# A change to a kernel

A Trainium2 kernel in raw Bass. Each change is traced through the code before it is run; then its result is given, and at the end why.

## The inputs

From the reference program:

~~~python
D_MODEL = 1024
BATCH = 1
SEQ = 512
DEPTH = 2
GRID_W = 64
CTX_LEN = 256
CONV_W = 1024
CONV_K = 3
N_HEADS = 8
N_KV_HEADS = 2
HEAD_DIM = 128
GROUP = N_HEADS // N_KV_HEADS
Q_BLOCK = 128
ROPE_THETA = 10000.0
ROPE_AXIS_DIM = HEAD_DIM // 2
ROPE_PAIRS = ROPE_AXIS_DIM // 2
ATTN_SCALE = HEAD_DIM ** -0.5
GLA_HEADS = 4
GLA_DK = D_MODEL // 2
GLA_DV = D_MODEL
GLA_DKH = GLA_DK // GLA_HEADS
GLA_DVH = GLA_DV // GLA_HEADS
GLA_RANK = 16
GLA_TAU = 16.0
GLA_CHUNK = 64
N_BRANCH = 3
EPS = 1e-6
IN_SPLITS = (CONV_W, CONV_W, CONV_W, CONV_W,
             N_HEADS * HEAD_DIM, N_KV_HEADS * HEAD_DIM, N_KV_HEADS * HEAD_DIM,
             N_HEADS * HEAD_DIM,
             GLA_DK, GLA_DK, GLA_DV, GLA_RANK, GLA_RANK, GLA_DV,
             N_BRANCH * D_MODEL)
IN_WIDTH = sum(IN_SPLITS)
DEPTH_2 = 1
HEAD_DIM_2 = 64
A_HEADS = 4
A_VDIM = 2 * HEAD_DIM_2
B_HEADS = 8
B_KV_HEADS = 2
B_WINDOW = 128
C_HEADS = 8
C_KV_HEADS = 2
CMP_BLOCK = 32
CMP_STRIDE = 16
CMP_HIDDEN = 256
def setup_inputs(seed=0):
    out = dict(first_inputs(seed))
    for name, value in second_inputs(seed + 1).items():
        if name != "x":
            out[name + "_2"] = value
    return out
def setup_inputs(seed=0):
    import zlib
    import numpy as np
    out = dict(_drawn_inputs(seed))
    spreads = {}
    factors = {'g_post': 3.087,
     'q_norm_g': 8.0,
     'k_norm_g': 8.0,
     'b_decay_fwd': 8.0,
     'b_decay_bwd': 8.0,
     'gla_norm_g': 7.551,
     'b_gate': 8.0,
     'sinks_2': 50.693,
     'qk_gain_2': 3.066,
     'diff_subln_2': 4.12}
    for name, (base, spread) in spreads.items():
        noise = np.random.default_rng([zlib.crc32(name.encode()), seed]).standard_normal(out[name].shape)
        drawn = base * np.exp(spread * noise) if base else spread * noise
        out[name] = __import__('jax').numpy.asarray(drawn.astype(out[name].dtype))
    for name, factor in factors.items():
        out[name] = (out[name] * factor).astype(out[name].dtype)
    return out
~~~

## The kernel

This version passes the check below. Parts that the changes do not touch are left out, as marked.

~~~python
from contextlib import ExitStack, contextmanager
import numpy as np
import concourse.bass as bass
from concourse import mybir
F32 = mybir.dt.float32
F32R = mybir.dt.float32r
ACT = mybir.ActivationFunctionType
ALU = mybir.AluOpType
AX = mybir.AxisListType
ds = bass.ds
P = 128
D = 1024
KT = D // P
LAT, CTX = 512, 256
ALL = LAT + CTX
LT, CT = LAT // P, CTX // P
NT = LT + CT
DEPTH = 2
HEADS, HD = 8, 128
GHEADS, DK, DV = 4, 128, 256
RANK = 16
TAU = 16.0
EPS = 1e-6
# ... lines 24 to 30 stand in the diff
CK = CQ + HEADS * HD
CV = CK + 256
CZA = CV + 256
GQ = CZA + 1024
GK = GQ + 512
GV = GK + 512
GR = GV + 1024
GZ = GR + 2 * RANK
CMG = GZ + 1024
AQ, AK, AV = 0, 512, 1024
BQ = 1536
BK = BQ + 512
BV = BK + 128
CQ2 = BV + 128
CKV = CQ2 + 512
CG = CKV + 768
MG2 = CG + 24
NB2 = 31
BUCKETS = 32
TOE = LAT + P - 1
FF = 4096
R_BADA, R_GPRE, R_GPOST, R_CONV, R_GLAG, R_BG, R_QG, R_KG, R_C = 0, 24, 32, 40, 64, 66, 90, 91, 92
R_ROWS = 108
LAM0 = 0.8 - 0.6
GELU = float(np.sqrt(2 / np.pi))
PHASES = [f"{p}{l}" for l in range(DEPTH)
                             for p in ("attn", "branch1_", "gla", "branch2_", "conv", "branch0_")[:6 if l == 0 else 4]] \
    + ["kv2", "cmp", "heads", "up", "down", "end"]
# ... lines 59 to 63 left out
def constants():
    i = np.arange(P)
    c = {"ident": np.eye(P), "ones": np.ones((P, P)), "blk": (i[:, None] // 64 == i[None] // 64),
         "anti": np.eye(P)[::-1]}
    rot = np.zeros((P, P))
    for d in range(P):
        if d % 64 < 32:
            rot[d + 32, d] = -1
        else:
            rot[d - 32, d] = 1
    c["rot"] = rot
    t = np.arange(LAT)
    pos = np.stack([t // 64, t % 64]).astype(np.float32)
    freq = (np.float32(10000.0) ** (-np.arange(32, dtype=np.float32) * np.float32(2.0) / np.float32(64))).astype(np.float32)
    ang = pos[i // 64] * freq[i % 32][:, None]
    c["cos"], c["sin"] = np.cos(ang), np.sin(ang)
    s, t = i[:, None], i[None, :]
    sums, pairs = [], []
    for back in (False, True):
        m = np.zeros((9, P, P))
        k = np.zeros((8, P, P))
        m[0], m[8] = (s <= t), (s > t)
        for lv in range(LEVELS):
            h = 64 >> lv
            mid = (t // (2 * h)) * 2 * h + h
            m[1 + lv] = np.where(t >= mid, (s >= mid) & (s <= t), (s > t) & (s < mid))
            k[lv] = (s // (2 * h) == t // (2 * h)) & (s % (2 * h) < h) & (t % (2 * h) >= h)
        k[7] = s == t
        if back:
# ... lines 93 to 106 stand in the diff
C2_COLS = 2 * (TOE + 1) + 2 * LT * 32
def constants2():
    dist = LAT - 1 - np.arange(TOE)
    n = np.maximum(dist, 0)
    nf = np.maximum(n, 1).astype(np.float32)
    large = 16 + (np.log(nf / np.float32(16)) / np.float32(np.log(128 / 16)) * 16).astype(np.int32)
    bucket = np.where(n < 16, n, np.minimum(large, BUCKETS - 1))
    out = np.zeros((P, 2 * (TOE + 1) + 2 * LT * 32), np.float32)
    for w, ok in enumerate((dist >= 0, (dist >= 0) & (dist < 128))):
        b = np.where(ok, bucket, BUCKETS)
        out[b, w * (TOE + 1) + np.arange(TOE)] = 1
    t = np.arange(LAT)
    keep = (np.arange(NB2)[None] * 16 + 31 <= t[:, None]).reshape(LT, P, NB2)[:, ::-1].transpose(1, 0, 2)
    base = 2 * (TOE + 1)
    m = out[:, base:].reshape(P, 2, LT, 32)
    m[:, 0, :, :NB2] = keep
    m[:, 1, :, :NB2] = np.where(keep, 0, NEG)
    return out
class Steps:
    def __init__(self, eng, sem):
        self.eng, self.sem, self.base, self.k = eng, sem, 0, 0
    def __call__(self, ins):
        ins.then_inc(self.sem, 1)
        self.k += 1
    def settle(self):
        self.eng.wait_ge(self.sem, self.base + self.k)
    @contextmanager
    def loop(self, i, n, per):
# ... lines 135 to 139 left out
class Turns:
    def __init__(self, size):
        self.size, self.k, self.add = size, 0, 0
    def slot(self):
        return self.k % self.size
    def earlier(self):
        return self.k // self.size + self.add
    def number(self):
        return self.k + self.add * self.size
    def next(self):
        self.k += 1
    def uses_of(self, slot):
        return (self.k - slot + self.size - 1) // self.size + self.add
    @contextmanager
    def loop(self, i, n, per):
        assert per % self.size == 0, per
        start = self.k
        self.add = i * (per // self.size)
        yield
        assert self.k == start + per, (self.k - start, per)
        self.k, self.add = start + n * per, 0
N_INPUTS = 1 + 10 * DEPTH + 5
def two_blocks(nc, a, out, stop=None):
    ctx = ExitStack()
    with ctx:
# ... lines 165 to 169 left out
        def sb_twins(name, shape, cuts=()):
            with nc.sbuf_tensor(name, shape, F32) as plain:
                pass
            edges = [0, *cuts, int(np.prod(shape[1:]))]
# ... lines 174 to 192 left out
        stat = sb("stat", [P, 4, 8])
        FREE = 2 * KT * ALL + 15424
        arena = sb_twins("arena", [P, FREE], [2 * KT * ALL])
        stage, zz = sb_twins("stage", [P, ALL]), sb_twins("zz", [P, 2, ALL])
        ps = ctx.enter_context(nc.psum_tensor("ps", [P, 8 * 512], F32))
        small = sb("small", [P, 96])
        cond_t, cond_s = small[:, 0:16], small[:, 16:32]
        cond0 = small[:, 32:48].rearrange("p (a b) -> p a b", a=2)
        conds = [cond0, sb("cond1", [P, 2, 8])[:]]
        eps, one = small[:, 48:49], small[:, 49:50]
        consts, onec = eps, one
        used = [0]
        whi = ctx.enter_context(nc.sbuf_tensor("whi", [P, RING, KT, P], F32R))[:]
        ringR = as_part(ring[:])
        def take(*shape, at=None):
            n = int(np.prod(shape))
            o = used[0] if at is None else at
            used[0] = o + n
            assert used[0] <= FREE, (shape, used[0], FREE)
            v = arena[:, o:o + n]
            if len(shape) == 2:
                v = v.rearrange("p (a b) -> p a b", a=shape[0])
            if len(shape) == 3:
                v = v.rearrange("p (a b c) -> p a b c", a=shape[0], b=shape[1])
            return v
        def const(name):
            o, w = C_AT[name]
            return con[:, o:o + w]
# ... lines 221 to 227 stand in the diff
        y_in = take(NT, D, at=0)
        tab = [take(P) for _ in range(3)]
        sqb = take(2, ALL, at=base)
        rs = take(ALL)
        lnb = take(ALL)
        tha = take(ALL)
        tmp = take(ALL)
        conv_u = take(LAT + 2 + CTX + 2)
        conv_t = take(ALL)
        bcopy = take(ALL)
        rounded = take(KT * ALL)
        mod_ring = take(4, 2, 512, at=used[0] - KT * ALL)
        mod_sum = take(4, 512)
        ADA = 2048
        ada = [arena[:, o:o + ADA] for o in [base + 2400 + ADA * k for k in range(6)] + [KT * ALL + 3 * P + ADA * k for k in range(2)]]
        x_squared = arena[:, KT * ALL + 3 * P + 2 * ADA:KT * ALL + 3 * P + 2 * ADA + D]
        mod_row = arena[0:2, base:base + ADA]
        token_ms, token_ln, token_rs = (stat[:, j, 0:NT] for j in range(3))
        diag = zz[:, 0]
        gin = arena[:, base:base + 4 * ALL].rearrange("p (s n) -> p s n", s=4)
        more = base + 15424
        assert used[0] <= more
        kT = take(2, ALL, at=base)
        vN = take(NT, 256)
        qT = take(2, ALL)
        qsq = take(ALL)
        qln = take(ALL)
        qrs = take(ALL)
        rope_t = take(LAT)
        rope_s = take(LAT)
        prob = take(2, ALL)
        pT = take(NT, LAT)
        pTc = take(CT, CTX)
        zth = take(ALL)
        zsi = take(ALL)
        gr = take(ALL, at=base)
        gwd = take(2, 512)
        gq = take(ALL)
        gk = take(ALL)
        gv = take(NT, DV)
        gla = take(2, NT, P)
        gtmp = take(2, ALL)
        gqE = take(3, 8 * P)
        gkE = take(2, 8 * P)
        gatt = take(2, P)
# ... lines 273 to 279 stand in the diff
        spare = [C_AT["cos"][0]]
        def take_con(*shape):
            n = int(np.prod(shape))
            o = spare[0]
            spare[0] = o + n
            assert spare[0] <= C_COLS
            v_ = con[:, o:o + n]
            if len(shape) == 2:
                v_ = v_.rearrange("p (a b) -> p a b", a=shape[0])
            return v_
        con2 = take_con(C2_COLS)
        onehot = con2[:, 0:2 * (TOE + 1)].rearrange("p (w m) -> p w m", w=2)
        cmask = con2[:, 2 * (TOE + 1):].rearrange("p (k t c) -> p k t c", k=2, t=LT)
        vA = take_con(LT, 512)
        vB, vS, vW = (take_con(LT, P) for _ in range(3))
        y2 = take(12, LAT, at=0)
        acc2 = acc
        kB, kS, kW = take(LAT, at=base), take(LAT), take(LAT)
        gates = take(LT, 24)
        kc = take(64)
        vc = take(2, 64)
        lam, sinkb = small[:, 50:54], small[:, 54:62]
        stat2 = small[:, 64:96].rearrange("p (a b) -> p a b", a=4)
        n2sq, n2ln, n2rs, n2raw = take(LAT), take(LAT), take(LAT), take(LAT)
        assert used[0] >= base + 4 * ALL
        base2 = used[0]
        relb = take(20, at=base2)
        brow = take(2, TOE + 1)
# ... lines 308 to 353 left out
        def bank(b, n=512):
            return ps[:, b * 512:b * 512 + n]
        def pair(s, n=ALL):
            return ps[:, s * 1024:s * 1024 + n]
        gE_half = [bank(2 + c, LEVEL_COLS) for c in range(2)]
        gE_levels = bank(2, 1024).rearrange("p (c n) -> p c n", c=2)[:, :, 0:LEVEL_COLS]
        gE_sums = bank(4, 2 * P).rearrange("p (c m) -> p c m", c=2)
        kturn, s_new = ps[:, 4 * 512 + 2 * P:4 * 512 + 3 * P], ps[:, 7 * 512 + DV:8 * 512]
# ... lines 362 to 386 left out
        sum_done, e_ready, qk_ready, att_done = (sem(n) for n in ("sum_done", "e_ready", "qk_ready", "att_done"))
        att_ready, k_turned, kN_ready = sem("att_ready"), sem("k_turned"), sem("kN_ready")
        o_done, o_read, s_done, s_ready = sem("o_done"), sem("o_read"), sem("s_done"), sem("s_ready")
        gsq_ready, gms_done, grs_ready, gla_out = (sem(n) for n in ("gsq_ready", "gms_done", "grs_ready", "gla_out"))
        masked, values_half = sem("masked"), sem("values_half")
# ... lines 392 to 413 left out
        for i in range(4):
            pT_use = 7 * i
            for kind, g, subs in (("A", 0, ("c",)), ("B", 0, ("b",)), ("B", 1, ("b",)),
                                  ("C", 0, ("sel", "win", "cmp")), ("C", 1, ("sel", "win", "cmp"))):
                for sub in subs:
                    for qt in range(LT):
                        lo = max(qt - 1, 0) * P if kind == "B" else 0
                        w = NB2 if sub == "cmp" else (qt + 1) * P - lo
                        for part in ("c0", "c1") if sub == "c" else (sub,):
                            heads2.append(dict(i=i, kind=kind, g=g, qt=qt, sub=part, lo=lo, w=w, turn=turns2,
# ... lines 424 to 436 left out
        for i in range(4):
            for c in range(4 if i < 3 else GATES2 - gates_planned):
                if i < 3:
                    FILL_TILES.append(("query", 4 * i + c))
                for _ in range(2 if i < 3 and c == 3 else 1):
                    FILL_TILES.append(("gate", gates_planned))
# ... lines 443 to 454 left out
        def planned_fill():
# ... lines 456 to 458 left out
            for n in range(units):
                spent += unit_us(n)
                while at < KT * len(FILL_TILES) and n >= free and spent + step_us <= share * (n + 1):
                    tile, k = divmod(at, KT)
                    plan[n].append((tile, k))
# ... lines 464 to 483 left out
        def mm(o, l, r, first, last):
            return nc.tensor.matmul(o, l, r, start=first, stop=last)
        def row(buf, j, lo=0, hi=None):
# ... lines 487 to 495 left out
        def gla_units(l):
# ... lines 497 to 499 left out
            for a_, b_ in zip(fwd, bwd):
                for d, t in ((0, a_), (1, b_)):
                    full = l == 0 or t < LT
                    units.append((d, t, full, t in seen, f))
                    if full:
                        seen.add(t)
# ... lines 506 to 531 left out
        F_BASE = [0, GHEADS * GU[0][1]]
# ... lines 533 to 538 left out
        def _(sp):
# ... lines 540 to 554 left out
            def keep_x(n, rows=None):
                for h in range(2):
                    if rows is not None:
                        sp.wait_ge(x_new, rows + 4 * h + 4)
# ... lines 559 to 574 left out
            for l in range(DEPTH):
# ... lines 576 to 613 left out
                if l == 0:
                    sp.dma_start(con[:, first_con + 2 * LAT:C_AT["room"][0]], a["con"][:, first_con + 2 * LAT:C_AT["room"][0]]).then_inc(sums_in, 16)
# ... lines 616 to 623 left out
                for i in range(GHEADS):
                    load_two(w, i * DV + GV)
# ... lines 626 to 651 left out
            sp.dma_start(lamb, a["diff_lambda_2"][0].rearrange("(o a) b -> o (a b)", o=1).to_broadcast([P, 256])).then_inc(in2, 16)
            sp.dma_start(sinkb, a["sinks_2"].to_broadcast([P, 8])).then_inc(in2, 16)
# ... lines 654 to 735 left out
        def _(pool):
            tiles, splits = Turns(RING), Turns(RING)
            v = nc.gpsimd
            def split(kt=KT, m=P):
# ... lines 740 to 745 left out
                v.tensor_tensor(hi, raw, ones[:, 0:m].unsqueeze(1).to_broadcast([P, kt, m]), ALU.mult).then_inc(w_rounded, 1)
# ... lines 747 to 777 left out
        def _(pe):
# ... lines 779 to 800 left out
            def product_of_parts(o, w, x, first, last):
                mm(o, w[0], x[0], first, False)
                mm(o, w[0], x[1], False, False)
                return mm(o, w[1], x[0], False, last)
# ... lines 805 to 807 left out
            def turned_tile(src, n=ALL, kt=KT, m=P, rows=None, between={}):
                w, s = begin_tile()
                for lo, hi in spans(n):
                    for k in range(kt):
                        if rows is not None and lo == 0:
                            pe.wait_ge(rows[0], rows[1] + k + 1)
# ... lines 814 to 817 left out
            def two_turned_tiles(n, rows):
# ... lines 819 to 822 left out
                for j, o in enumerate((pair(uses.slot()), bank(6, ALL))):
                    slot = (tiles.k + j) % RING
                    two.append(((rounded_tile(slot), ringR[:, slot]), o, spans((ALL, n)[j])))
                for k in range(KT):
                    pe.wait_ge(rows[0], rows[1] + k + 1)
# ... lines 828 to 845 left out
            def two_token_tiles(nt, between={}):
# ... lines 847 to 852 left out
                two = slice(0, 4, 3) if s == 3 else slice(s, s + 2)
# ... lines 854 to 872 left out
            def square_sum(f, n):
                pe.wait_ge(sq_ready, norms[0] * KT + f + 1)
                for lo, hi in spans(n):
                    last = mm(bank(4, 1024)[:, lo:hi], ones, sqb[:, f % 2, lo:hi], f == 0, f == KT - 1)
# ... lines 877 to 882 left out
            def summed_tiles(src, n):
                parts_made[0] += KT
                for f in range(KT):
                    turned_tile(src, n, rows=(part_lo, parts_made[0] - KT))
# ... lines 887 to 902 left out
            def branch(n):
                parts_made[0] += KT
                with pe.Fori(0, 2) as i, tiles.loop(i, 2, 4), uses.loop(i, 2, 4), splits.loop(i, 2, 4):
                    for _ in range(4):
                        turned_tile(yP, n, rows=(part_lo, parts_made[0] - KT))
            gates_out, z_out = [0], [0]
            fills = []
            for l in range(DEPTH):
                n = ALL if l == 0 else LAT
                qu = QU[l]
                if l == 0:
                    pe.wait_ge(cond_ready, DEPTH)
                    def modulation(k):
                        pe.wait_ge(ada_in[k], 16)
                        for j in range(4):
                            last = mm(bank(4 + j)[0:2], conds[0][:, :, k], ada[k][:, j * 512:(j + 1) * 512], k == 0, k == KT - 1)
# ... lines 919 to 923 left out
                    for lo, hi in spans(ALL):
                        last = mm(pair(uses.slot())[:, lo:hi], ones, diag[:, lo:hi], True, True)
# ... lines 926 to 938 left out
                def conv(i, with_mods):
                    for s in range(4):
                        turned_tile(hP, n)
                        if s == 3 and with_mods:
                            pe.wait_ge(mod_summed, i + 1)
                            pe.wait_ge(mod_read, i)
                            for m in range(4):
                                for c in range(2):
                                    last = mm(bank(6)[:, 2 * m + c:2 * m + c + 1], mod_sum[:, c, m * P:(m + 1) * P],
                                              ones[:, 0:1], True, True)
                            last.then_inc(mod_used, 1)
                def norm_mm(c, m, free=None):
                    pe.wait_ge(qsq_ready, c + 1)
                    pe.wait_ge(*(free or (rot_read, c)))
                    for lo, hi in spans(m):
                        last = mm(bank(4, 1024)[:, lo:hi], ones, qsq[:, lo:hi], True, True)
                    last.then_inc(qms_done, 1)
                def rotate(c, src, free=None):
                    pe.wait_ge(qn_ready, c + 1)
                    pe.wait_ge(*(free or (qms_read, c + 1)))
                    mm(bank(4), rot, src[:, 0:LAT], True, True).then_inc(rot_done, 1)
# ... lines 960 to 967 left out
                def step(h):
# ... lines 969 to 973 left out
                    def scores(t):
# ... lines 975 to 978 left out
                        if t < LT:
                            mm(bank(6), qs, kT[:, kv, 0:LAT], True, True)
                            mm(bank(7, CTX), qs, kT[:, kv, LAT:ALL], True, True).then_inc(scores_done, 1)
                        else:
                            mm(bank(6, CTX), qs, kT[:, kv, LAT:ALL], True, True).then_inc(scores_done, 1)
# ... lines 984 to 1016 left out
                    for s in range(NT):
                        last = mm(bank(4), vN[:, s, kv * P:(kv + 1) * P], pT[:, s], s == 0, s == NT - 1)
                    if qu > LT:
                        for s in range(CT):
                            last = mm(bank(5, CTX), vN[:, LT + s, kv * P:(kv + 1) * P], pTc[:, s], s == 0, s == CT - 1)
# ... lines 1022 to 1036 left out
                def head(i):
# ... lines 1038 to 1040 left out
                    f0 = i * nf + F_BASE[l]
                    fillers, edges = gla_fillers(l, i), fill_edges(l, i)
                    room = 1 if n == ALL else 2
                    def fill(p, lo=0, hi=None):
                        for step in range(edges[p], edges[p + 1])[lo:hi]:
                            at, k = divmod(step, KT)
                            if k == 0:
                                pe.wait_ge(w_split, splits.number() + 1)
                                pe.wait_ge(gate_tanh, gates_out[0] + sum(b is not None for b in fills[:len(fills) + 1 - room]))
                                pe.wait_ge(zz_done, z_out[0] + sum(b is None for b in fills[:len(fills) + 1 - room]))
                                fills.append(fillers[at][0])
                            o = pair(0, 1024) if room == 1 else bank(1 - len(fills) % 2)
# ... lines 1053 to 1058 left out
                                splits.next()
                    def decays():
                        pe.wait_ge(wd_in, 64 * (l + 1))
                        pe.wait_ge(grs_ready, hh * 2)
                        pe.wait_ge(s_ready, u0)
                        for d in range(2):
                            for t in range(NT):
                                last = mm(bank(4 + 2 * d, 1024)[:, t * P:(t + 1) * P], gr[0:33, t * P:(t + 1) * P],
                                          gwd[0:33, d, i * P:(i + 1) * P], True, True)
                        last.then_inc(dec_done, 1)
                    two_token_tiles(NT, {1: [decays]})
                    turned_tile(hP)
                    def exponents(j):
                        d, t, full = units[j][:3]
                        pe.wait_ge(qk_ready, u0 + j)
                        pe.wait_ge(kN_ready, u0 + j)
                        pe.wait_ge(la_ready, hh * 2 + d + 1)
                        if full:
                            for h in range(2):
                                for c, rows in enumerate((slice(0, 64), slice(64, P))):
                                    mm(gE_half[c], gla_parts[h][rows, d, t], sums_part[rows, d, 0:LEVEL_COLS], h == 0, h == 1)
                        for h in range(2):
                            last = mm(bank(4, 2 * P), gla_parts[h][:, d, t], sums_part[:, d, LEVEL_COLS:SUM_COLS], h == 0, h == 1)
                        last.then_inc(sum_done, 1)
                    def keys(j):
                        pe.wait_ge(qk_ready, u0 + j + 1)
                        nc.tensor.transpose(kturn, gkE[:, j % 2, 7 * P:8 * P], ident).then_inc(k_turned, 1)
                    def levels(j):
# ... lines 1087 to 1108 stand in the diff
                        mm(s_new, gkN[:, j % 2], gv[:, t], True, True).then_inc(s_done, 1)
                    pe.wait_ge(pair_free[1], uses.uses_of(1))
                    exponents(0)
                    all_read()
                    fill(0)
                    for j in range(NU):
                        keys(j)
                        fill(j + 1, hi=1)
                        if j + 1 < NU:
                            exponents(j + 1)
                        levels(j)
                        fill(j + 1, lo=1)
                        if j:
                            outputs(j - 1)
                    if not last_head:
                        pe.wait_ge(qk_ready, u0 + NU)
                        pe.wait_ge(gate_tanh, gates_out[0] + sum(b is not None for b in fills))
                        pe.wait_ge(zz_done, z_out[0] + sum(b is None for b in fills))
                        turned_tile(hP, n)
                    outputs(NU - 1)
                    pe.wait_ge(masked, f0 + nf)
                    pe.wait_ge(gsq_ready, hh + 1)
                    for lo, hi in spans(n):
                        for v in range(2):
                            last = mm(bank(4, 1024)[:, lo:hi], ones, gsq[:, v, lo:hi], v == 0, v == 1)
                    last.then_inc(gms_done, 1)
                for i in range(GHEADS):
                    head(i)
# ... lines 1137 to 1152 left out
            def block_norm_mm(c, m, n=LAT):
                pe.wait_ge(sq2_ready, c + 1)
                pe.wait_ge(rs2_ready, c)
                mm(bank(3, n), m, n2sq[:, 0:n], True, True).then_inc(ms2_done, 1)
# ... lines 1157 to 1160 left out
            for w_ in range(2):
                for lo, hi in ((0, 512), (512, TOE)):
                    last = mm(pair(w_)[0:20, lo:hi], relb[0:BUCKETS + 1, 0:20], onehot[0:BUCKETS + 1, w_, lo:hi], True, True)
            last.then_inc(rows_mm, 1)
            pe.wait_ge(rows_done, 2)
            turned_tile(hP, LAT, rows=(h_lo, made_h[0]))
# ... lines 1167 to 1171 left out
            turned_tile(hP, LAT, between={1: [lambda: block_norm_mm(0, blk)]})
            turned_tile(hP, LAT, between={1: [lambda: block_norm_mm(1, blk)]})
            token_tile(LT)
            block_norm_mm(2, blk)
# ... lines 1176 to 1181 left out
            for kv in range(2):
                for g in range(2):
                    for r in range(2):
                        last = mm(bank(2 * kv + g)[r * 64:(r + 1) * 64], ident[:, g * 64:(g + 1) * 64], tk[:, kv], True, True)
                    last.then_inc(tk_twice, 1)
            for kv, w1 in enumerate((w1k, w1v)):
                pe.wait_ge(hid_ready, kv + 1)
                for m in range(2):
                    for j in range(16):
                        last = mm(bank(6 - 2 * kv)[:, m * 62:(m + 1) * 62], w1[:, j, m * P:(m + 1) * P], tpos[:, kv, :, j],
# ... lines 1192 to 1194 left out
            for k in range(2):
                last = mm(bank(0, 2 * NB2), w2k[:, k], hid[:, 0, k * 62:(k + 1) * 62], k == 0, k == 1)
            last.then_inc(hid_done, 1)
            block_norm_mm(3, blk, 2 * NB2)
            pe.wait_ge(hid_ready, 4)
            for g in range(2):
                for k in range(2):
                    o = k * 62 + g * NB2
                    last = mm(bank(2)[0:NB2, g * 64:(g + 1) * 64], hid[:, 1, o:o + NB2], w2v[:, k], k == 0, k == 1)
# ... lines 1204 to 1206 left out
            for c in range(4):
                turned_tile(hP, LAT)
                if c:
                    block_norm_mm(NORM0 + c - 1, blk)
            block_norm_mm(NORM0 + 3, blk)
            all_read()
            def scores(n):
# ... lines 1214 to 1226 left out
                mm(b, q, k, True, True).then_inc(scores2, 1)
# ... lines 1228 to 1241 left out
            def values(i, kind, g, step, per):
                mine = [u for u in heads2 if u["i"] == i and u["kind"] == kind and u["g"] == g]
                at = [pT_slot(u["use"]) for u in mine if u["qt"] == 0 and u["use"] is not None]
                rows = slice(g * 64, g * 64 + 64)
# ... lines 1246 to 1251 left out
                if kind == "A":
                    for s in range(LT):
                        steps.append([(bank(1)[:, s * P:], vA[:, s, i * P:(i + 1) * P], pT2[:, at[0] + s, s * P:],
                                       s == 0, s == LT - 1)])
                elif kind == "B":
                    for t in range(LT):
                        steps.append([(bank(1)[rows, t * P:(t + 1) * P], vB[:, s, rows], pT2[:, at[0] + s, t * P:(t + 1) * P],
                                       s == max(t - 1, 0), s == t) for s in range(max(t - 1, 0), t + 1)])
                else:
                    for s in range(LT):
                        steps.append([(bank(1)[rows, s * P:], vS[:, s, rows], pT2[:, at[0] + s, s * P:], s == 0, False)])
                        steps.append([(bank(1)[rows, s * P:], vW[:, s, rows], pT2[:, at[1] + s, s * P:], False, False)])
                    steps.append([(bank(1)[rows, :], vc[0:NB2, g], pTcmp[0:NB2], False, True)])
                for args in sum(steps[step * per:(step + 1) * per], []):
                    last = mm(*args)
# ... lines 1267 to 1283 left out
            mm(bank(1, 96), anti, gates.rearrange("p t m -> p (t m)"), True, True).then_inc(gates_turned, 1)
# ... lines 1285 to 1287 left out
            for n in range(4 * NS2 + 3):
# ... lines 1289 to 1299 left out
                for q in ended(n - 1, "query"):
                    pe.wait_ge(fill_kept, q + 1)
                    pe.wait_ge(sq2_ready, NORM0 + 4 + q + 1)
                    mm(bank(2), blk, n2sq, True, True).then_inc(ms2_done, 1)
                if i < 4 and m == 13:
                    pe.wait_ge(sqA_ready, i + 1)
                    pe.wait_ge(o2_read, 3 * i + 1)
                    mm(bank(1), ones, sqA, True, True).then_inc(msA_done, 1)
# ... lines 1308 to 1310 left out
            for g in range(GATES2):
                b = g // KT
                turned_tile([x[:, 4 * b:4 * b + 4] for x in y2P], LAT, kt=4, rows=(part_lo, parts_made[0] - 12 + 4 * b))
            summed_tiles(acc2P, LAT)
            with pe.Fori(0, 8) as i, tiles.loop(i, 8, 4), uses.loop(i, 8, 4), splits.loop(i, 8, 4):
                for _ in range(4):
                    turned_tile(h3P, LAT, rows=(h_lo, made_h[0]))
# ... lines 1318 to 1343 left out
        def _(act):
# ... lines 1345 to 1364 left out
            def last_read():
                k = uses.k - 1
                act.wait_ge(pair_free[k % 2], k // 2 + 1 + uses.add)
# ... lines 1368 to 1378 left out
            rows_in, kept, halves = [0], [0], [0]
# ... lines 1380 to 1418 left out
            def rows(dst, r, src, c0=0):
# ... lines 1420 to 1423 left out
            for l in range(DEPTH):
                dst = tab[l]
                rows(dst, R_BADA, as_rows(a["b_ada"][l]))
                rows(dst, R_GPRE, as_rows(a["g_pre"][l]))
                rows(dst, R_GPOST, as_rows(a["g_post"][l]))
                rows(dst, R_CONV, a["conv_w"][l].rearrange("k (r c) -> (k r) c", c=P))
                rows(dst, R_GLAG, as_rows(a["gla_norm_g"][l]))
                rows(dst, R_BG, as_rows(a["b_gate"][l]))
                rows(dst, R_QG, as_rows(a["q_norm_g"][l]))
                rows(dst, R_KG, as_rows(a["k_norm_g"][l]))
                rows(dst, R_C, as_rows(a["c"][0]))
                rows(dst, R_C + 8, as_rows(a["c_ctx"]))
            rows(tab[2], S_GAIN, a["qk_gain_2"][0])
            rows(tab[2], S_GAIN, a["qk_gain_2"][0], c0=64)
            rows(tab[2], S_SUB, a["diff_subln_2"])
            rows(tab[2], S_MIX, as_rows(a["norm_mix_2"][0]))
            rows(tab[2], S_MLP, as_rows(a["norm_mlp_2"][0]))
# ... lines 1441 to 1457 left out
            for l in range(DEPTH):
# ... lines 1459 to 1478 left out
                def copy_values(dst):
                    halves[0] += 1
                    for lo, hi in ((0, LT), (LT, NT)):
                        if lo:
                            act.wait_ge(w_used, tiles.number() + 1)
                        else:
                            act.wait_ge(values_half, halves[0])
# ... lines 1486 to 1557 left out
                def queries():
                    p = product()
                    release(do(gq[:, 0:n], pair(p, n), ACT.Copy, scale=DK ** -0.5))
                def head(i):
# ... lines 1562 to 1565 left out
                    room = 1 if n == ALL else 2
                    filled = [0]
                    def fill_out(p):
                        while (filled[0] + 1) * KT <= edges[p + 1] and filled[0] < len(fillers):
# ... lines 1570 to 1572 left out
                            src = pair(0, n) if room == 1 else bank(fi % 2)
# ... lines 1574 to 1592 left out
                    copy_values(gv)
                    p = product()
                    release(do(gk, pair(p), ACT.Copy))
# ... lines 1596 to 1617 left out
                    inverse_root(gtmp[:, 0, 0:n], gtmp[:, 1, 0:n], bank(4, n), DV, (grs_ready, hh * 2 + 1))\
# ... lines 1619 to 1828 left out
        def _(dve):
# ... lines 1830 to 1853 left out
            def last_read():
                k = uses.k - 1
                dve.wait_ge(pair_free[k % 2], k // 2 + 1 + uses.add)
# ... lines 1857 to 1877 left out
            def branch(b, l, n, by_rows=False):
# ... lines 1879 to 1881 left out
                for f in range(KT):
# ... lines 1883 to 1886 left out
                    release(stt(tmp[:, 0:n], gin[:, f % 4, 0:n], 1.0, pair(p, n), ALU.add, ALU.mult))
# ... lines 1888 to 1891 left out
                    else:
                        stt(dst, tmp[:, 0:n], 0.5, dst, ALU.mult, ALU.add).then_inc(acc_made, 1)
# ... lines 1894 to 1898 left out
            def weigh_mods(j, buf, ks):
                for k in ks:
# ... lines 1901 to 1903 left out
                    for c in range(2):
# ... lines 1905 to 1907 left out
                        else:
                            own(stt(sum_, m_, c_, sum_, ALU.mult, ALU.add))
# ... lines 1910 to 1912 left out
            for l in range(DEPTH):
                n = ALL if l == 0 else LAT
                qu = QU[l]
                def over(o, w):
                    return par[l][:, o:o + w].unsqueeze(2).to_broadcast([P, w, 2])
                modl = mods[:, 24 * l:24 * l + 24]
                if l == 0:
                    for k in range(DEPTH):
                        dve.wait_ge(cond_tanh, k + 1)
                        pc = par[k][:, R_C:R_C + 16]
                        own(stt(cond_s, cond_t, 1.0, pc, ALU.add, ALU.mult))
# ... lines 1924 to 1952 left out
                    v.tensor_tensor(modl[:, 0:16], pair(uses.slot(), 32).rearrange("p (a b) -> p a b", b=2), over(R_BADA, 16),
                                    ALU.add).then_inc(pair_free[uses.slot()], 1)
                    dve.wait_ge(pair_free[uses.slot()], uses.earlier() + 1)
                    uses.next()
                else:
                    own(v.tensor_tensor(modl, modl, over(R_BADA, 24), ALU.add))
# ... lines 1959 to 1961 left out
                own(stt(scale1[:], modl[:, 8:16], 1.0, over(R_GPRE, 8), ALU.add, ALU.mult))
# ... lines 1963 to 1991 left out
                def rotated_tile(c, dst):
                    dve.wait_ge(rot_read, c + 1)
                    dve.wait_ge(qn_ready, c + 1)
                    v.tensor_tensor(dst[:, 0:LAT], rope_t, rope_s, ALU.add).then_inc(q_ready, 1)
# ... lines 1996 to 2005 left out
                def step(h):
# ... lines 2007 to 2011 left out
                    def maximum(t):
# ... lines 2013 to 2015 left out
                        own(v.reduce_max(st[:, 0:1], bank(6, w), AX.X))
# ... lines 2017 to 2042 left out
                    stt(zsi[:, 0:n], zth[:, 0:n], 1.0, pair(p, n), ALU.add, ALU.mult).then_inc(pair_free[p], 1)
# ... lines 2044 to 2058 left out
                if l == 0:
                    dve.wait_ge(sums_in, 16)
                    own(v.tensor_copy(sums_part, sums))
# ... lines 2062 to 2065 left out
                def head(i):
                    hh = i + GHEADS * l
                    u0 = hh * NU
                    f0 = i * nf + F_BASE[l]
                    fillers, edges = gla_fillers(l, i), fill_edges(l, i)
                    room = 1 if n == ALL else 2
                    filled = [0]
                    def fill_out(p):
                        while (filled[0] + 1) * KT <= edges[p + 1] and filled[0] < len(fillers):
                            fi = sum(GLA_FILL[l][:i]) + filled[0]
                            src = pair(0, n) if room == 1 else bank(fi % 2)
                            if fillers[filled[0]][0] is None:
                                z_out[0] += 1
                                dve.wait_ge(zf_tanh, z_out[0])
                                stt(zz[:, filled[0], 0:n], stage[:, 0:n], 1.0, src, ALU.add, ALU.mult).then_inc(zz_done, 1)
# ... lines 2081 to 2087 left out
                        own.settle()
                        v.tensor_tensor(gla_parts[1][:, d].rearrange("p t m -> p (t m)"), gtmp[:, d],
                                        gla_parts[0][:, d].rearrange("p t m -> p (t m)").bitcast(F32),
                                        ALU.subtract).then_inc(la_ready, 1)
                    own(v.memset(gS, 0.0))
                    for s in range(2):
                        k = uses.k - 1 - s
                        dve.wait_ge(pair_free[k % 2], k // 2 + 1 + uses.add)
                    def decayed(j):
                        d, t, full = units[j][:3]
                        dve.wait_ge(e_ready, u0 + j + 1)
                        dve.wait_ge(s_done, u0 + max(j - 2, 0))
                        dve.wait_ge(s_ready, u0 + max(j - 2, 0))
                        dve.wait_ge(k_turned, u0 + max(j - 1, 0))
                        e = 0 if d else P - 1
                        own(v.tensor_copy(gdec[:, j % 3:j % 3 + 1], gE_sums[:, 0, e:e + 1]))
                        tokens = slice(t * P, (t + 1) * P)
                        if full:
                            for dst, x in ((gqE[:, j % 3], gq), (gkE[:, j % 2], gk)):
                                x = x[:, tokens].rearrange("p (c t) -> p c t", c=2).unsqueeze(2).to_broadcast([P, 2, LEVELS, 64])
                                own(v.tensor_tensor(dst[:, 0:2 * LEVEL_COLS].rearrange("p (l c t) -> p c l t", l=LEVELS, c=2),
                                                    gE_levels.rearrange("p c (l t) -> p c l t", l=LEVELS), x, ALU.mult))
                            own(v.tensor_tensor(gqE[:, j % 3, 7 * P:8 * P], gE_sums[:, 0], gq[:, tokens], ALU.mult))
                        ins = v.tensor_tensor(gkE[:, j % 2, 7 * P:8 * P], gE_sums[:, 1], gk[:, tokens], ALU.mult)
                        ins.then_inc(qk_ready, 1)
                    def mask(j):
                        d, t, full, seen, f = units[j]
                        if not full:
# ... lines 2116 to 2126 stand in the diff
                        if full:
                            dve.wait_ge(o_done, f0 + f + 1)
                            ts_ = slice(t * P, (t + 1) * P)
                            dst = y[:, 2 * i:2 * i + 2, ts_]
                            o_ = bank(7, DV).rearrange("p (a t) -> p a t", a=2)
                            if seen:
                                dve.wait_ge(o_read, f0 + f)
                                v.tensor_tensor(dst, dst, o_, ALU.add).then_inc(o_read, 1)
                            else:
                                v.tensor_copy(dst, o_).then_inc(o_read, 1)
                        own.settle()
                        dve.wait_ge(s_ready, u0 + j)
                        stt(gS[:, d], gS[:, d], gdec[:, j % 3:j % 3 + 1], s_new, ALU.mult, ALU.add).then_inc(s_ready, 1)
                    decayed(0)
                    for j in range(NU):
                        if j + 1 < NU:
                            decayed(j + 1)
                        mask(j)
                        if j:
                            keep(j - 1)
                        fill_out(j + 1)
                    keep(NU - 1)
                    dve.wait_ge(grs_ready, hh * 2 + 2)
                    for a_ in range(2):
                        dst = row(y, 2 * i + a_, 0, n)
                        ins = stt(dst, dst, par[l][:, R_GLAG + a_:R_GLAG + a_ + 1], gtmp[:, 0, 0:n], ALU.mult, ALU.mult)
                        if a_ == 0:
                            own(ins)
# ... lines 2155 to 2179 left out
                def conv_row(i):
# ... lines 2181 to 2185 left out
                    stt(tmp[:, 0:n], tha[:, 0:n], 1.0, pair(p, n), ALU.add, ALU.mult).then_inc(pair_free[p], 1)
# ... lines 2187 to 2202 left out
                    for at, o, w in stretches:
# ... lines 2204 to 2206 left out
                        for k in (1, 2):
                            own(stt(t, conv_u[:, at + k:at + k + w], col(par[l], i + (R_CONV + 8 * k)), t, ALU.mult, ALU.add))
# ... lines 2209 to 2227 left out
                if l == 0:
                    dve.wait_ge(mod_read, KT)
                    own(v.tensor_tensor(modl[:, 16:24], modl[:, 16:24], over(R_BADA + 16, 8), ALU.add))
# ... lines 2231 to 2244 left out
                for f in range(KT):
                    own(v.tensor_tensor(y[:, f, 0:n], y[:, f, 0:n], rs[:, 0:n], ALU.mult))
                    own.settle()
                    for k, (lo, hi) in enumerate(spans(n)):
                        ins = stt(xT[:, f, lo:hi], y[:, f, lo:hi], gpost[:, f, k:k + 1], xT[:, f, lo:hi], ALU.mult, ALU.add)
# ... lines 2250 to 2269 left out
            for k in range(2):
                own(v.tensor_tensor(lamp, lamb[:, 128 * k:128 * k + 64], lamb[:, 128 * k + 64:128 * k + 128], ALU.mult))
                own.settle()
                v.tensor_reduce(lam[:, k:k + 1], lamp, AX.X, ALU.add).then_inc(lam_sum, 1)
# ... lines 2274 to 2282 left out
            own(v.tensor_scalar(lam[:, 0:1], lam[:, 0:1], -LAM0, None, ALU.add))
# ... lines 2284 to 2289 left out
            own(v.tensor_scalar(gates, gates, 0.5, 0.5, ALU.mult, ALU.add))
            if phase_end("kv2"):
                return
            for kv in range(2):
                for g in range(2):
                    dve.wait_ge(tk_twice, 2 * kv + g + 1)
                    for r in range(2):
                        half = slice(r * 64, (r + 1) * 64)
                        src = bank(2 * kv + g)[half]
                        win = bass.AP(src.tensor, src.offset + r, [list(src.ap[0]), [16, NB2], [2, 16]])
                        ins = v.tensor_tensor(tpos[half, kv, g * NB2:(g + 1) * NB2], win,
                                              pos[half, kv].unsqueeze(1).to_broadcast([64, NB2, 16]), ALU.add)
# ... lines 2302 to 2306 left out
            for kv in range(2):
# ... lines 2308 to 2312 left out
                own(v.tensor_scalar(u_, u_, 0.044715, 1.0, ALU.mult, ALU.add))
# ... lines 2314 to 2316 left out
                own(stt(u_, u_, 1.0, x_, ALU.add, ALU.mult))
# ... lines 2318 to 2337 left out
            def maximum(n):
# ... lines 2339 to 2348 left out
                v.tensor_tensor_reduce(out=b, in0=b, in1=bias, scale=-1.0, scalar=least, op0=ALU.add, op1=ALU.min,
                                       accum_out=st[:, 1:2]).then_inc(max2, 1)
            def normalise(n):
# ... lines 2352 to 2356 left out
                if u["kind"] == "B":
                    own(v.tensor_tensor(st[:, 2:3], st[:, 2:3], st[:, 4:5], ALU.add))
# ... lines 2359 to 2364 left out
                elif u["sub"] == "c1":
# ... lines 2366 to 2368 left out
                    ins = stt(pr, e, st[:, 5:6], pr, ALU.mult, ALU.add)
# ... lines 2370 to 2410 left out
            for g in range(GATES2):
# ... lines 2412 to 2416 left out
                release(stt(pieces[0], gate_in2[g % 4], 1.0, pieces[1], ALU.add, ALU.mult))
# ... lines 2418 to 2421 left out
                else:
                    stt(dst, tmp2, 0.5, dst, ALU.mult, ALU.add).then_inc(acc_row, 1)
# ... lines 2424 to 2426 left out
            def residual():
                p = uses.slot()
                dst = row(xT, add_at[0], 0, LAT)
                return v.tensor_tensor(dst, dst, bank(2 * p), ALU.add)
# ... lines 2431 to 2477 left out
~~~

## The check

Each version is built for the chip and then run in the instruction-level simulator with its race detector on. The run must end, and the outputs must be finite and agree with the reference within bounds. A version can fail by a data race, a semaphore race, a deadlock, NaN or inf, wrong values, a read of memory that it has not written, or a refusal by the build. The simulator fills memory that was never written with NaN and refuses most reads of bytes that still belong to an earlier tile.

## Change 1, to the kernel above

~~~diff
--- before.py
+++ after.py
@@ -24,7 +24,7 @@
 LEVELS = 7
 LEVEL_COLS = LEVELS * 64
 SUM_COLS = LEVEL_COLS + 2 * 128
-CON_ROOM = 2 * (9 * 128 - SUM_COLS)
+CON_ROOM = 2 * (9 * 128 - SUM_COLS) + 2 * (8 * 128 - LEVEL_COLS)
 NEG = -1e30
 CB, CC, CX, CZ = 0, 1024, 2048, 3072
 CQ = 4096
@@ -93,14 +93,15 @@
             m, k = m[:, ::-1, ::-1], k[:, ::-1, ::-1]
         own_half = np.concatenate([m[1:8, :64, :64], m[1:8, 64:, 64:]], axis=1)
         sums.append(np.concatenate([own_half.transpose(1, 0, 2).reshape(P, -1), m[0], m[8]], axis=1) / TAU)
-        pairs.append(k.transpose(1, 0, 2).reshape(P, -1))
+        own_pairs = np.concatenate([k[1:8, :64, :64], k[1:8, 64:, 64:]], axis=1)
+        pairs.append(own_pairs.transpose(1, 0, 2).reshape(P, -1))
     c["sums"], c["pairs"] = np.concatenate(sums, 1), np.concatenate(pairs, 1)
     c["room"] = np.zeros((P, CON_ROOM))
     return np.concatenate([np.asarray(v, np.float32) for v in c.values()], axis=1)
 C_AT = {}
 _at = 0
 for _n, _w in (("ident", P), ("ones", P), ("blk", P), ("anti", P), ("rot", P), ("cos", LAT), ("sin", LAT),
-               ("sums", 2 * SUM_COLS), ("pairs", 2 * 8 * P), ("room", CON_ROOM)):
+               ("sums", 2 * SUM_COLS), ("pairs", 2 * LEVEL_COLS), ("room", CON_ROOM)):
     C_AT[_n] = (_at, _w)
     _at += _w
 C_COLS = _at
@@ -221,7 +222,7 @@
         ident, ones, blk, anti, rot = (const(n) for n in ("ident", "ones", "blk", "anti", "rot"))
         cos, sin = const("cos"), const("sin")
         sums = const("sums").rearrange("p (d n) -> p d n", d=2)
-        pairs = const("pairs").rearrange("p (d l t) -> p d l t", d=2, l=8)
+        pairs = const("pairs").rearrange("p (d n) -> p d n", d=2)
         y = take(KT, ALL)
         acc = take(KT, ALL)
         base = used[0]
@@ -273,7 +274,7 @@
         gkN = take(2, P)
         gS = take(2, DV)
         gdec = take(3)
-        gam = take(8, P)
+        gam = take(LEVEL_COLS)
         gla_parts = as_part(gla), as_part(gtmp.rearrange("p d (t m) -> p d t m", t=NT))
         sums_part = as_part(sums)
         gsq = gqE.rearrange("p a b -> p (a b)")[:, 0:2 * ALL].rearrange("p (a b) -> p a b", a=2)
@@ -1087,22 +1088,31 @@
                         d, t, full, _, f = units[j]
                         if full:
                             pe.wait_ge(masked, f0 + f)
+                            halves = [slice(0, 64), slice(64, P)]
+                            keys_of = [gkE[:, j % 2, lv * P:(lv + 1) * P] for lv in range(LEVELS)]
+                            queries_of = [gqE[:, j % 3, lv * P:(lv + 1) * P] for lv in range(LEVELS)]
+                            mm(bank(6, 64)[halves[d]], keys_of[0][:, halves[d]], queries_of[0][:, halves[1 - d]], True, True)
+                            keys_of.append(gk[:, t * P:(t + 1) * P])
+                            queries_of.append(gq[:, t * P:(t + 1) * P])
                             for lv in range(LEVELS):
-                                mm(bank(5, 1024)[:, lv * P:(lv + 1) * P], gkE[:, j % 2, lv * P:(lv + 1) * P],
-                                   gqE[:, j % 3, lv * P:(lv + 1) * P], True, True)
-                            mm(bank(5, 1024)[:, 7 * P:8 * P], gk[:, t * P:(t + 1) * P], gq[:, t * P:(t + 1) * P],
-                               True, True).then_inc(att_done, 1)
+                                for half in halves:
+                                    last = mm(bank(5, LEVEL_COLS)[half, lv * 64:(lv + 1) * 64], keys_of[lv + 1][:, half],
+                                              queries_of[lv + 1][:, half], True, True)
+                            last.then_inc(att_done, 1)
                     def outputs(j):
                         d, t, full, _, f = units[j]
                         if full:
                             pe.wait_ge(s_ready, u0 + j)
                             pe.wait_ge(att_ready, f0 + f + 1)
                             pe.wait_ge(o_read, f0 + f)
+                            halves = [slice(0, 64), slice(64, P)]
                             for v in range(2):
                                 mm(bank(7, DV)[:, v * P:(v + 1) * P], gS[:, d, v * P:(v + 1) * P], gqE[:, j % 3, 7 * P:8 * P],
                                    True, False)
-                                last = mm(bank(7, DV)[:, v * P:(v + 1) * P], gv[:, t, v * P:(v + 1) * P], gatt[:, f % 2],
-                                          False, True)
+                                values_of, o = gv[:, t, v * P:(v + 1) * P], bank(7, DV)[:, v * P:(v + 1) * P]
+                                mm(o[:, halves[1 - d]], values_of[halves[d]], gatt[halves[d], f % 2, 64:P], False, False)
+                                mm(o[:, halves[1 - d]], values_of[halves[1 - d]], gatt[halves[1 - d], f % 2, 0:64], False, True)
+                                last = mm(o[:, halves[d]], values_of[halves[d]], gatt[halves[d], f % 2, 0:64], False, True)
                             last.then_inc(o_done, 1)
                         pe.wait_ge(kN_ready, u0 + j + 1)
                         pe.wait_ge(s_ready, u0 + j)
@@ -2116,11 +2126,13 @@
                             return
                         dve.wait_ge(att_done, f0 + f + 1)
                         dve.wait_ge(att_ready, f0 + f)
-                        v.tensor_tensor(gam, bank(5, 1024).rearrange("p (l t) -> p l t", l=8), pairs[:, d],
-                                        ALU.mult).then_inc(masked, 1)
+                        dve.wait_ge(o_done, f0 + max(f - 1, 0))
+                        rows = slice(64 * d, 64 * d + 64)
+                        own(v.tensor_copy(gatt[rows, f % 2, 64:P], bank(6, 64)[rows]))
+                        v.tensor_tensor(gam, bank(5, LEVEL_COLS), pairs[:, d], ALU.mult).then_inc(masked, 1)
                         dve.wait_ge(masked, f0 + f + 1)
-                        dve.wait_ge(o_done, f0 + max(f - 1, 0))
-                        v.tensor_reduce(gatt[:, f % 2], gam.rearrange("p l t -> p t l"), AX.X, ALU.add).then_inc(att_ready, 1)
+                        v.tensor_reduce(gatt[:, f % 2, 0:64], gam.rearrange("p (l t) -> p t l", l=LEVELS), AX.X,
+                                        ALU.add).then_inc(att_ready, 1)
                     def keep(j):
                         d, t, full, seen, f = units[j]
                         dve.wait_ge(s_done, u0 + j + 1)
~~~

### Trace

1. The diff, hunk by hunk.
- `CON_ROOM` grows by 2·(1024−448) = 1152 columns.
- `constants`: `pairs` keeps the two diagonal 64×64 blocks of `k[1:8]`, shape [128, 448] per direction.
- `C_AT`: `pairs` is 896 wide; the `pairs` view becomes `p d n`.
- `gam` shrinks from 1024 to 448 columns.
- `levels` (PE): level 0 goes to `bank(6, 64)[halves[d]]`; seven masks × two halves go to `bank(5, 448)`; `att_done` sits on the last matmul.
- `outputs` (PE): the `gv`·`gatt` matmul becomes three 64-row matmuls into `bank(7, DV)`; `o_done` on the last.
- `mask` (DVE): the `o_done` wait moves up, a `tensor_copy` from bank 6 into `gatt[rows, f % 2, 64:P]` is added, and the reduce writes `gatt[:, f % 2, 0:64]`.

2. Constant space. `pairs` loses 2048 − 896 = 1152 columns and `room` gains 1152, so `C_COLS` and the `take_con` assert are unchanged. The load of `con[:, first_con + 2 * LAT:C_AT["room"][0]]` follows `C_AT` and still covers `pairs`. `gam` shrinking only lowers `used[0]`.

3. Mask arithmetic. `k[0]` with h = 64 keeps s%128 < 64 and t%128 ≥ 64: the full block of keys 0..63 by queries 64..127. For d = 0 the new matmul takes keys `halves[0]`, queries `halves[1]`, output on partitions 0..63. For d = 1 the mask is reversed on both axes, giving keys 64..127 and queries 0..63, which is `halves[1]`, `halves[0]` on partitions 64..127. The block is all ones, so no mask is needed. Levels 1..6 have blocks of at most 64 and `k[7]` is the diagonal, so all lie in the two diagonal blocks. `own_pairs` is [7, 128, 64], transposed to [128, (l t)], and column block `lv` of bank 5 holds `keys_of[lv + 1]`: lv = 0 is level 1 with `k[1]`, lv = 5 is level 6, lv = 6 is the appended `gk`, `gq` with `k[7]`. A level's 128 columns in `gkE` are `(c t)` inside `(l c t)`, so `[:, half]` picks the tokens of that half. The indices agree.

4. Matmuls of `levels`. Each has K = 128 (operands on partitions 0..127), M = 64, N = 64, and `True, True`. Outputs start at partition 0 or 64, so they are two column tiles of one row tile. The Trainium skill, "PSUM — Partial Sum Buffer", allows different column tiles into one bank on disjoint partitions. Each `first_mm` clears bits only, so the seven column blocks keep their data. All 128 × 448 values of bank 5 are written before `gam` reads them, and DVE reads bank 6 only on the rows written.

5. Reuse of banks 5 and 6. `levels` waits for `masked ≥ f0 + f`. For f = 1 that is the increment on the `gam` multiply of `mask` f = 0, which reads bank 5. The copy out of bank 6 is issued just before that multiply on the same FIFO engine and reports only to `own`. Does `masked` cover it? No semaphore names it directly; it depends on the earlier DVE read ending before the later instruction completes. This stays a secondary suspicion.

6. Reuse of `gatt`. `mask` f writes slot f % 2, last read by `outputs` f − 2, which brings `o_done` to f0 + f − 1. The wait `o_done ≥ f0 + max(f - 1, 0)` now stands ahead of both writes: f = 2 needs f0 + 1, f = 3 needs f0 + 2. Can the earlier wait hang? `outputs(j − 2)` is issued on PE before `levels(j)`, whose `att_done` DVE already awaits two lines above, so it cannot.

7. Read of `gatt[halves[d], f % 2, 64:P]` on PE. `outputs` waits for `att_ready ≥ f0 + f + 1`, raised by the reduce, two DVE instructions after the copy. Between them DVE waits for `masked ≥ f0 + f + 1`. The copy's completion is again implied by queue order rather than by its own semaphore, the same kind of doubt as step 5. The columns 64:128 of the other half are never written and never read.

8. Values and written-bits in `outputs`, d = 0, v = 0. The `gS` matmul has `True, False` and writes bank 7 columns 0..127 on all partitions, setting their bits. Then queries 64..127 receive values of keys 0..63 times `gatt[0:64, ·, 64:128]`, then keys 64..127 times `gatt[64:128, ·, 0:64]`; queries 0..63 receive keys 0..63 times `gatt[0:64, ·, 0:64]`. All fall on set bits. v = 1 clears the bank's bits after v = 0 has ended. For d = 1 the halves swap correctly. The sums equal the old ones.

9. Row tiles in `outputs`. The new matmuls have K = 64 and M = 128. The Trainium skill, "TensorE: Matmul & The Clock Gate", states that the row position follows the start partition of `lhsT` and `rhs`, and that matmuls in distinct row groups run concurrently. For d = 0, v = 0:
- second matmul: operands on partitions 0..63, row tile 0, output bank 7, columns 64..127, partitions 0..127;
- third: `values_of[halves[1 - d]]` on partitions 64..127, row tile 64, output the same bank, same columns, same partitions;
- fourth: row tile 0 again, bank 7, columns 0..63.
No `then_inc` or `wait_ge` stands between these three; `o_done` hangs only on `last`. Is program order enough? The Trainium skill, "PSUM — Partial Sum Buffer", states that different row tiles cannot access one bank at the same time, that software must synchronise them, and that such writes into one bank × quadrant raise the collision error at four or more fp32 columns. Here there are 64 columns on all four quadrants. `exponents` also uses rows 0..63 and 64..127, but sends them to `gE_half[0]` and `gE_half[1]`, banks 2 and 3, so it is separated by bank; the new code is not. Nothing closes this. It arises in the first `outputs` call with `full` true, and in layer 0 every unit is full, so `outputs(0)` of head 0 meets it.

10. Legality of the rest. The copy reads PSUM and writes fp32 SBUF on the same start partition, 0 or 64; the multiply has one PSUM input. Operand pairs of each matmul start on the same partition. No refusal by the build follows from the printed lines.

11. Weighing. Space, indices, written-bits and the waits on `o_done` close. The copy's ordering in steps 5 and 7 is possible trouble of the same class. The conflict of step 9 is fixed by the instruction stream and present on every schedule: two row tiles write bank 7 back to back with nothing ordering them. The version is expected to fail there first, as a PSUM bank conflict reported as a data race.

Verdict before the run: it fails with a data race (chance of passing: 17 in 100).

### Result

The version failed with a data race.

~~~text
PsumBankConflict: PSUM bank conflict (core 0): PE WRITE(ps) and the earlier PE WRITE(ps) both use PSUM bank 7, partitions 0-31, and nothing orders them: the earlier instruction is PE instruction #2699 and engine PE is only synchronized with PE instructions through #2652. PSUM collision: two Tensor Engine matmuls from different row tiles (stationary operands at SBUF partitions 0 and 64, tiling mode 64x128) write the same PSUM bank quadrant (partitions 0-127 and 0-127) without ordering. The PE array runs different row tiles of one tiling mode concurrently; on trn2 this is NRT error 1004 (PSUM_COLLISION) at 4 or more fp32 columns per matmul and silently wrong sums at 1-2 columns.
Prior Instruction I-5049 :  PE Matmult out=[dt.float32@ps_set+3648:[[4096, 128], [1, 64]]] in=[dt.float32@arena_set+25408:[[27712, 64], [1, 64]], dt.float32@arena_set+16640:[[27712, 64], [1, 128]]] start_tensor_calc=False stop_tensor_calc=False tile_size=(64, 128) tile_position=(0, 0) 
Current Instruction I-5050 :  PE Matmult out=[dt.float32@ps_set+3648:[[4096, 128], [1, 64]]] in=[dt.float32@arena_set+1798912:[[27712, 64], [1, 64]], dt.float32@arena_set+1790208:[[27712, 64], [1, 128]]] start_tensor_calc=False stop_tensor_calc=True tile_size=(64, 128) tile_position=(64, 0) 
~~~

## Why change 1 failed

Another version passed the same check. Against the failing version (the hunks that bear on the fault; one other is left out):

~~~diff
--- before.py
+++ after.py
@@ -275,6 +275,7 @@
         gS = take(2, DV)
         gdec = take(3)
         gam = take(LEVEL_COLS)
+        gdiag = take(64)
         gla_parts = as_part(gla), as_part(gtmp.rearrange("p d (t m) -> p d t m", t=NT))
         sums_part = as_part(sums)
         gsq = gqE.rearrange("p a b -> p (a b)")[:, 0:2 * ALL].rearrange("p (a b) -> p a b", a=2)
@@ -1105,14 +1107,11 @@
                             pe.wait_ge(s_ready, u0 + j)
                             pe.wait_ge(att_ready, f0 + f + 1)
                             pe.wait_ge(o_read, f0 + f)
-                            halves = [slice(0, 64), slice(64, P)]
                             for v in range(2):
                                 mm(bank(7, DV)[:, v * P:(v + 1) * P], gS[:, d, v * P:(v + 1) * P], gqE[:, j % 3, 7 * P:8 * P],
                                    True, False)
-                                values_of, o = gv[:, t, v * P:(v + 1) * P], bank(7, DV)[:, v * P:(v + 1) * P]
-                                mm(o[:, halves[1 - d]], values_of[halves[d]], gatt[halves[d], f % 2, 64:P], False, False)
-                                mm(o[:, halves[1 - d]], values_of[halves[1 - d]], gatt[halves[1 - d], f % 2, 0:64], False, True)
-                                last = mm(o[:, halves[d]], values_of[halves[d]], gatt[halves[d], f % 2, 0:64], False, True)
+                                last = mm(bank(7, DV)[:, v * P:(v + 1) * P], gv[:, t, v * P:(v + 1) * P], gatt[:, f % 2],
+                                          False, True)
                             last.then_inc(o_done, 1)
                         pe.wait_ge(kN_ready, u0 + j + 1)
                         pe.wait_ge(s_ready, u0 + j)
@@ -2126,13 +2125,17 @@
                             return
                         dve.wait_ge(att_done, f0 + f + 1)
                         dve.wait_ge(att_ready, f0 + f)
-                        dve.wait_ge(o_done, f0 + max(f - 1, 0))
-                        rows = slice(64 * d, 64 * d + 64)
-                        own(v.tensor_copy(gatt[rows, f % 2, 64:P], bank(6, 64)[rows]))
                         v.tensor_tensor(gam, bank(5, LEVEL_COLS), pairs[:, d], ALU.mult).then_inc(masked, 1)
                         dve.wait_ge(masked, f0 + f + 1)
-                        v.tensor_reduce(gatt[:, f % 2, 0:64], gam.rearrange("p (l t) -> p t l", l=LEVELS), AX.X,
-                                        ALU.add).then_inc(att_ready, 1)
+                        own(v.tensor_reduce(gdiag, gam.rearrange("p (l t) -> p t l", l=LEVELS), AX.X, ALU.add))
+                        own.settle()
+                        dve.wait_ge(o_done, f0 + max(f - 1, 0))
+                        own(v.tensor_tensor(gatt[:, f % 2].rearrange("p (c t) -> p c t", c=2),
+                                            gdiag.unsqueeze(1).to_broadcast([P, 2, 64]),
+                                            blk.rearrange("p (c t) -> p c t", c=2), ALU.mult))
+                        own.settle()
+                        rows, cols = slice(64 * d, 64 * d + 64), slice(64 * (1 - d), 64 * (1 - d) + 64)
+                        v.tensor_copy(gatt[rows, f % 2, cols], bank(6, 64)[rows]).then_inc(att_ready, 1)
                     def keep(j):
                         d, t, full, seen, f = units[j]
                         dve.wait_ge(s_done, u0 + j + 1)
~~~

The conflict is in `outputs`, between `mm(o[:, halves[1 - d]], values_of[halves[d]], ...)` and `mm(o[:, halves[1 - d]], values_of[halves[1 - d]], ...)`. The message shows both I-5049 and I-5050 writing `ps_set+3648`. That is 7·512 + 64: bank 7, columns 64..127, 128 partitions, so d = 0, v = 0. Their tile positions are (0, 0) and (64, 0). The offsets 1798912 − 25408 and 1790208 − 16640 equal 64·27712 − 64 and 64·27712: partition 64, with `gatt` moving from column 64 to column 0. No increment or wait stands between the two.

The rule comes from the Trainium skill, "PSUM — Partial Sum Buffer": different row tiles may not access one bank at once, and software must synchronise them. The message agrees. The old code escaped because its `gv`·`gatt` matmul spanned all 128 partitions.

The repair restores that single matmul on `gatt[:, f % 2]`, so no 64-row tiles remain in `outputs`. DVE now builds the full block: `gdiag` times `blk` fills the diagonal blocks and zeroes the others, and a copy from `bank(6, 64)[rows]` then fills `gatt[rows, f % 2, cols]`. This is a cure, not a silencing. By that page a chip would raise `PSUM_COLLISION` at 64 columns (not run).

The trace in hindsight. Step 9 decided it: row tiles 0 and 64, bank 7, columns 64..127, as the message prints. Step 9's claim that `outputs(0)` of head 0 meets it first agrees with the printed loop of `gla_units`, which puts d = 0 first and makes every unit of layer 0 full; the message confirms d = 0, v = 0 but names no head.

The doubt of step 5 about the bank 6 copy is not settled by the run, because it stopped on the bank conflict. The passing version no longer has the doubt of step 7: the copy itself carries `att_ready`. For step 5 the printed hunks do not show the cure: the copy now comes after the `masked` increment that `levels` waits for, and what else orders the reuse of bank 6 is not printed. Steps 3 and 8 are supported only in part, since the passing version, as far as its hunks are printed, keeps `pairs` and the matmuls of `levels` but drops the three matmuls of `outputs`.

To carry over. When a K = 128 matmul is split into matmuls whose operands start at partitions 0 and 64, check the output bank of each: different row tiles of one tiling mode writing one bank × quadrant need a semaphore wait or an explicit drain between them, or separate banks, since program order on TensorE does not keep them apart.
